# A change to a kernel

A Trainium2 kernel in Tile. Each change is traced through the code before it is run; then its result is given, and at the end why.

## The inputs

From the reference program:

~~~python
D_MODEL = 1024
BATCH = 1
SEQ = 512
DEPTH = 1
N_MEM = 256
D_FF = 2816
NORM_EPS = 1e-6
NEG_INF = -1e30
FORCE_SCORE = 1e4
NSA_HEADS = 8
NSA_GROUPS = 2
NSA_HPG = NSA_HEADS // NSA_GROUPS
NSA_HEAD_DIM = 64
CMP_BLOCK = 32
CMP_STRIDE = 16
CMP_HIDDEN = 256
SEL_BLOCK = 64
SEL_TOPK = 16
WINDOW = 512
WIN_QBLOCK = 128
SEL_QCHUNK = 16
REL_BUCKETS = 32
REL_MAX_DIST = 128
DN_HEADS = 4
DN_HEAD_DIM = 128
DN_CONV = 4
DN_CHUNK = 64
X_HEADS = 4
X_HEAD_DIM = 128
N_BRANCH = 3
NSA_Q = NSA_HEADS * NSA_HEAD_DIM
NSA_KV = NSA_GROUPS * NSA_HEAD_DIM
DN_W = DN_HEADS * DN_HEAD_DIM
X_W = X_HEADS * X_HEAD_DIM
IN_SPLITS = (NSA_Q, 6 * NSA_KV, 3 * NSA_HEADS, 3 * DN_W, DN_HEADS, DN_HEADS, DN_W, X_W)
IN_WIDTH = NSA_Q + 6 * NSA_KV + 3 * NSA_HEADS + 3 * DN_W + 2 * DN_HEADS + DN_W + X_W
kernel_name = "hybrid_nsa_deltanet_memory_macaron_block"
~~~

The reference program's inputs, by name, type and shape:

~~~text
x: float32 [1, 512, 1024]
mem: float32 [1, 256, 1024]
ffn1_pre_norm: float32 [1, 1024]
ffn1_w_gate: float32 [1, 1024, 2816]
ffn1_w_up: float32 [1, 1024, 2816]
ffn1_w_down: float32 [1, 2816, 1024]
ffn1_post_norm: float32 [1, 1024]
mix_pre_norm: float32 [1, 1024]
w_in: float32 [1, 1024, 3872]
cmp_pos_k: float32 [1, 32, 64]
cmp_pos_v: float32 [1, 32, 64]
cmp_k_w1: float32 [1, 2048, 256]
cmp_k_w2: float32 [1, 256, 64]
cmp_v_w1: float32 [1, 2048, 256]
cmp_v_w2: float32 [1, 256, 64]
rel_bias: float32 [32, 8]
dn_conv_w: float32 [1, 4, 1536]
dn_a_log: float32 [1, 4]
dn_dt_bias: float32 [1, 4]
dn_out_norm: float32 [1, 128]
mem_norm: float32 [1, 1024]
w_mem_kv: float32 [1, 1024, 1024]
w_branch_nsa: float32 [1, 512, 1024]
w_branch_dn: float32 [1, 512, 1024]
w_branch_mem: float32 [1, 512, 1024]
w_branch_gate: float32 [1, 1024, 3072]
w_out: float32 [1, 1024, 1024]
mix_post_norm: float32 [1, 1024]
ffn2_pre_norm: float32 [1, 1024]
ffn2_w_gate: float32 [1, 1024, 2816]
ffn2_w_up: float32 [1, 1024, 2816]
ffn2_w_down: float32 [1, 2816, 1024]
ffn2_post_norm: float32 [1, 1024]
~~~

## The kernel

This version passes the check below. Parts that the changes do not touch are left out, as marked.

~~~python
import contextlib
import math
import numpy as np
import concourse.bass as bass
import concourse.tile as tile
from concourse import mybir
from concourse._compat import with_exitstack
F32 = mybir.dt.float32
F32R = mybir.dt.float32r
BF16 = mybir.dt.bfloat16
I32 = mybir.dt.int32
AF = mybir.ActivationFunctionType
OP = mybir.AluOpType
AX = mybir.AxisListType
P = 128
D = 1024
KT = 8
TB = 4
SEQ = 512
NMEM = 256
DFF = 2816
FT = DFF // P
NH = 8
EPS = 1e-6
NEG = -1e30
RL, NJ = 640, 63
RC = RL + 16 * NJ
# ... lines 28 to 34 stand in the diff
        pool = lambda name, **k: ctx.enter_context(tc.tile_pool(name=name, **k))
        self.sp = pool("sp", bufs=2)
        self.cp = pool("cp", bufs=1)
        self.ring, self.ringi = None, 0
        self.nload, self.pool_every = 0, 0
        self.tp = pool("tp", bufs=2)
        self.wp = pool("wp", bufs=1)
        self.wx, self.nx = None, 0
        self.ps = pool("ps", bufs=1, space=bass.MemoryType.PSUM)
        self.dr = pool("dr", bufs=1, space=bass.MemoryType.DRAM)
        nc = self.nc
        wm = self.tp.tile([P, 512], BF16, tag="tmpb", bufs=2, name="wm")
# ... lines 47 to 50 left out
        pw = self.bank("o", "warm")
        for _ in range(PRM.get("warm", 10)):
            nc.tensor.matmul(pw, wm[:, :P], wm, start=True, stop=True)
        self.cst = self.cp.tile([P, C_END], F32, name="cst")
# ... lines 55 to 57 left out
        self.gpre = self.sp.tile([P, 4, KT], F32, name="gpre", bufs=1)
        self.msk = self.sp.tile([P, 9], F32, name="msk", bufs=1)
        nc.sync.dma_start(self.gpre, a["gains_pre"])
        self.x0 = x
# ... lines 62 to 64 left out
    BANKS = dict(mm=2, e=2, s=2, r=1, o=1)
    def mm(self, name="pmm"):
        return self.bank("mm", name)
    def bank4(self, i):
        return [self.bank(t, "acc_" + t) for t in (("mm", "mm", "o", "r"), ("e", "e", "s", "s"))[i]]
    def bank8(self):
        b = lambda t: self.bank(t, "acc_" + t)
        return [b("mm"), b("mm"), b("o"), b("r")], [b("e"), b("e"), b("s"), b("s")]
    WB, WX = (4, 3, 3), (2, 2, 1)
    def wload(self, src, n=512, lo=None):
        nc = self.nc
        wp, (r, h, l) = self.wp, self.WB
        self.nx += 1
        if self.wx is not None and self.nx % 3 == 0:
            wp, (r, h, l) = self.wx, self.WX
        ring = self.ring if self.ring and self.ringi >= 0 else (None, None)
        new = lambda i, tag, dt, bufs: wp.tile([P, n], dt, tag=tag, name=tag, bufs=bufs) if ring[i] is None else ring[i][:, self.ringi % KT]
        raw, hi = new(0, "wraw", F32, r), new(1, "whi", F32R, h)
        if lo is None:
            lo = wp.tile([P, n], F32R, tag="wlo", name="wlo", bufs=l)
        self.ringi += 1
        nc.sync.dma_start(raw, src)
        nc.scalar.copy(hi, raw)
        self.nload += 1
        eng = nc.gpsimd if self.pool_every and self.nload % self.pool_every == 0 else nc.vector
        eng.tensor_tensor(lo, raw, hi.bitcast(F32), op=OP.subtract)
        return hi, lo
    def wload2(self, src):
        return [self.wload(src[:, i * 512 : i * 512 + 512]) for i in range(2)]
    def mm3(self, out, lh, ll, rh, rl, first, last):
        t = self.nc.tensor
        t.matmul(out, lh, rh, start=first, stop=False)
        t.matmul(out, ll, rh, start=False, stop=False)
        t.matmul(out, lh, rl, start=False, stop=last)
    def split(self, hi, lo, src):
        self.nc.scalar.copy(hi, src)
        self.nc.vector.tensor_tensor(lo, src, hi.bitcast(F32), op=OP.subtract)
    def rsqrt(self, ss, n, scale, eps, name):
# ... lines 103 to 105 left out
        v.tensor_scalar(m, ss, float(scale), float(eps), op0=OP.mult, op1=OP.add)
# ... lines 107 to 116 left out
    def norm(self, xs, tbs, spread=False):
        nc = self.nc
        n = len(tbs)
        ss = self.sp.tile([P, n], F32, tag=f"ss{n}", name="ss")
# ... lines 121 to 130 left out
    def transp(self, xs, which, hi, lo, tbs, tags=("e",), ks=range(KT)):
# ... lines 132 to 142 left out
    def normT(self, xs, which, hi, lo, tbs, tags=("e",)):
        self.norm(xs, tbs)
        self.transp(xs, which, hi, lo, tbs, tags)
    def copy(self, eng, out, src):
        (self.nc.scalar.copy if eng == "s" else self.nc.vector.tensor_copy)(out, src)
# ... lines 148 to 152 left out
    def rowscale(self, xs, tbs, RB, engs, tag, after=None):
        nc = self.nc
        n = len(tbs)
        ss = self.sp.tile([P, n], F32, tag=f"ss{n}", name="ss")
# ... lines 157 to 170 left out
        nc.scalar.copy(RB[:, tbs[0] * P : tbs[0] * P + n * P], p)
    def sumsq(self, acc, s2, h, n):
        for i in range(n):
            jk = self.tp.tile([P, 512], BF16, tag="tmpa", bufs=2, name="junk")
            self.nc.scalar.activation(jk, acc[i], AF.Square, accum_out=s2[:, h, i : i + 1])
    def pn_tiles(self):
        return [self.cp.tile([P, 4, 512], F32, tag=t, name=t + "pn") for t in ("mth", "mtl")]
# ... lines 178 to 183 left out
    def postnorm(self, acc, x, gb, sc, tbs, store, tmp, pre=None, s2=None, last=False, spread=False, early=False):
# ... lines 185 to 187 left out
        if s2 is None:
            s2 = self.sp.tile([P, 2, n], F32, tag="s2", name="s2")
            self.sumsq(acc[0], s2, 0, n)
        else:
            s2 = s2[:, :, tbs[0] % s2.shape[2] :][:, :, :n]
        def gain(h):
            for i in range(n):
                if (h, i) not in pre:
                    t = pre[h, i] = tmp()
                    nc.vector.tensor_tensor(t, acc[h][i], gb[:, h], op=OP.mult)
        if last or early:
            gain(0)
        self.sumsq(acc[1], s2, 1, n)
        if early:
            gain(1)
        ss = self.sp.tile([P, n], F32, tag="ssp", name="ssp")
        nc.vector.tensor_tensor(ss, s2[:, 0], s2[:, 1], op=OP.add)
        if last:
            gain(1)
        r = self.rsqrt(ss, n, sc * sc / D, EPS, "rp")
# ... lines 208 to 211 left out
        for i, b in enumerate(tbs):
            for h in range(2):
                c = slice(h * 512, h * 512 + 512)
                if spread:
                    nc.scalar.activation(pre[h, i], pre[h, i], AF.Copy, scale=r[:, i : i + 1])
                    nc.gpsimd.tensor_tensor(x[b][:, c], x[b][:, c], pre[h, i], op=OP.add)
                else:
                    nc.vector.scalar_tensor_tensor(x[b][:, c], pre[h, i], r[:, i : i + 1], x[b][:, c], op0=OP.mult, op1=OP.add)
# ... lines 220 to 223 left out
    def ffn_tile(self, n, f, t, xh, xl, RB, H, banks=None, tags=("mm", "mm"), pre=None):
        nc = self.nc
        w = t.stop - t.start
        pg, pu = banks or (self.bank(tags[0], "pg")[:, :w], self.bank(tags[1], "pu")[:, :w])
        for i, (p, nm) in enumerate(((pg, "g"), (pu, "u"))):
            self.prod_fm(pre[i] if pre else self.wload2(self.a[f"ffn{n}_{nm}"][f]), xh, xl, t, p)
        sg = self.tp.tile([P, SEQ], F32, tag="tmpa", bufs=2, name="sg")[:, :w]
        nc.vector.tensor_tensor(sg, pg, RB[:, t], op=OP.mult)
        nc.scalar.activation(sg, sg, AF.Silu)
        nc.gpsimd.tensor_tensor(sg, sg, RB[:, t], op=OP.mult)
        nc.vector.tensor_tensor(H[:, f, t], sg, pu, op=OP.mult)
    OFFW = 48
    T_B11, T_B21, T_B22, T_T1, T_T2, T_T3, T_T4 = range(7)
    S_A11, S_A12, S_A22, S_S3, S_S1, S_S4, S_S2 = range(7)
    def fast_set(self, tiles):
# ... lines 239 to 276 stand in the diff
        q, s = X
        g, u = self.a[f"ffn{n}_g"][f], self.a[f"ffn{n}_u"][f]
        add = lambda *x: v.tensor_tensor(*x, op=OP.add)
        nc.sync.dma_start(q[:, 0], g[:, :512])
        nc.sync.dma_start(q[:, 3], u[:, :512])
        nc.sync.dma_start(q[:, 2], u[:, 512:])
        nc.sync.dma_start(q[:, 1], g[:, 512:])
        for i in range(3):
            nc.scalar.copy(hi[:, i], q[:, i])
        add(s, q[:, 3:4].to_broadcast([P, 2, 512]), q[:, 0:3:2])
        add(q[:, 3], s[:, 1], q[:, 0])
        v.tensor_tensor(lo[:, :3], q[:, :3], hi[:, :3].bitcast(F32), op=OP.subtract)
        add(q[:, 2], q[:, 3], q[:, 1])
        for i, (x, c) in enumerate(((s, slice(3, 5)), (q[:, 2:], slice(5, 7)))):
            for j in (1, 0) if i else (0, 1):
                nc.scalar.copy(hi[:, c.start + j], x[:, j])
            v.tensor_tensor(lo[:, c], x, hi[:, c].bitcast(F32), op=OP.subtract)
    def fast_tile(self, f, S, T, banks, s7, H):
        nc, v, te = self.nc, self.nc.vector, self.nc.tensor
        hi, lo = S
        a, q7, g, u = banks
        a, q7, u = a[:, :256], q7[:, :256], u[:, :256]
        def prod(out, w, t, start=False):
            th, tl = T[t]
            for k in range(4):
                c = slice(k * P, k * P + P)
                wh, wl = hi[:, w, c], lo[:, w, c]
                m = lambda x, y, **kw: te.matmul(out, x, y, skip_group_check=True, **kw)
                m(wh, th[:, k], start=start and k == 0, stop=False)
                m(wl, th[:, k], start=False, stop=False)
                m(wh, tl[:, k], start=False, stop=k == 3)
        prod(a, self.S_A11, self.T_B11, True)
        nc.scalar.activation(g[:, :256], a, AF.Copy, scale=-1.0)
        prod(q7, self.S_S3, self.T_T3, True)
        prod(a, self.S_S2, self.T_T2)
        nc.scalar.copy(u, a)
        prod(g[:, :256], self.S_A12, self.T_B21)
        nc.scalar.copy(s7, q7)
        prod(a, self.S_S1, self.T_T1)
        nc.scalar.activation(g[:, 256:], a, AF.Copy, scale=-1.0)
        prod(u, self.S_A22, self.T_T4)
        up = self.tp.tile([P, SEQ], F32, tag="tmpb", bufs=2, name="up")
        v.tensor_tensor(up[:, 256:], a, s7, op=OP.add)
        v.tensor_tensor(up[:, :256], u, s7, op=OP.add)
        prod(g[:, 256:], self.S_S4, self.T_B22)
# ... lines 322 to 348 stand in the diff
        n = 4 * len(ws)
        for k in range(n):
            wh, wl = ws[k // 4]
            c = slice((k % 4) * P, (k % 4) * P + P)
# ... lines 353 to 365 stand in the diff
            if step:
                step(k)
            for i in range(1 if k >= kts - lag else len(tbs)):
                mm(i, k)
        for i in range(1, len(tbs)):
            for k in range(kts - lag, kts):
                mm(i, k)
    def load_x(self, src, x=None, after=None, tbs=range(TB)):
        if x is None:
            ts = [self.tp.tile([P, 2, D], F32, tag=t, name=t, bufs=1) for t in ("xa", "xb")]
            x = [ts[b // 2][:, b % 2] for b in range(TB)]
        for b in tbs:
            i = self.nc.sync.dma_start(x[b], src[b * P : (b + 1) * P])
            if after is not None:
                self.order(i, after)
        return x
    def order(self, later, earlier):
        d = mybir.DependencyInfo(mybir.DependencyClass.NoSync, mybir.DependencyReason.DATA)
        self.tc.add_manual_dep(getattr(later, "ins", later), getattr(earlier, "ins", earlier).name, d, reason="order")
    def xt(self):
        return (self.cp.tile([P, KT, SEQ], F32R, tag="xth", name="xth"),
                self.cp.tile([P, KT, SEQ], F32R, tag="xtl", name="xtl"))
    def mem_norm(self):
        mh = self.cp.tile([P, KT, NMEM], F32R, tag="mth", name="mth")
        ml = self.cp.tile([P, KT, NMEM], F32R, tag="mtl", name="mtl")
        xm = self.tp.tile([P, 2, D], F32, tag="xa", name="xm", bufs=1)
# ... lines 392 to 394 left out
    def mem_k(self, h, mh, ml, d):
        p = self.prod_fm(self.wload2(self.a["mem_k"][h]), mh, ml, slice(0, NMEM))
        self.mem_out(p, d[0][:, h * NMEM : (h + 1) * NMEM])
    def mem_out(self, p, d):
        t = self.tp.tile([P, 512], F32, tag="tmpb", name="mkv", bufs=2)[:, : p.shape[1]]
        self.nc.scalar.copy(t, p)
        self.nc.sync.dma_start(d, t)
    def mem_v(self, mh, ml, d):
        pv = [self.mm("pmv0"), self.mm("pmv1")]
        for k in range(KT):
            wh, wl = self.wload(self.a["mem_v"][0, k])
            for b in range(2):
                t = slice(b * P, b * P + P)
                self.mm3(pv[b], mh[:, k, t], ml[:, k, t], wh, wl, k == 0, k == KT - 1)
        for b in range(2):
            self.mem_out(pv[b], d[1][:, b * 512 : (b + 1) * 512])
    def tm_prod(self, wname, n, uh, ul):
        ps = [self.bank(t, "ptm") for t in ("mm", "mm", "o", "r")]
        for k in range(KT):
            wh, wl = self.wload(self.a[wname][k], n)
            for b in range(TB):
                t = slice(b * P, b * P + P)
                self.mm3(ps[b][:, :n], uh[:, k, t], ul[:, k, t], wh, wl, k == 0, k == KT - 1)
        return ps
    def in_vs(self, uh, ul, mp, vt):
# ... lines 420 to 422 left out
        for b in range(TB):
            nc.scalar.copy(sm[:, b], ps[b][:, 256:288])
            nc.scalar.copy(vt[:, b], ps[b][:, :256])
# ... lines 426 to 432 left out
    def dn_scalars(self, sm, mp):
# ... lines 434 to 442 left out
        xa, na, mx, e, z, z2, pl = (t(s) for s in ("xa", "na", "mx", "spe", "spz", "spz2", "spp"))
# ... lines 444 to 447 left out
        v.tensor_scalar(mx, xa, 0.0, None, op0=OP.max)
# ... lines 449 to 492 left out
    def dn_head(self, h, s, y, sc, dp, d):
# ... lines 494 to 507 left out
        ss = dp.tile([P, TB], F32, tag="dss", name="dss", bufs=4)
# ... lines 509 to 520 left out
        T = (dp if s else self.da).tile(T4, F32, tag="qkT"[s::2], name="qkT"[s::2], bufs=4 if s else 1)
# ... lines 522 to 561 left out
        self.nc.vector.tensor_tensor(dst, p, dec, op=OP.mult)
    def dma(self, k):
        return getattr(self.nc, PRM.get("dma", {}).get(k, "sync"))
    def dn_subst(self, h, dp):
        nc, v, g = self.nc, self.nc.vector, self.nc.gpsimd
        NB = 16 * TB
# ... lines 568 to 571 left out
        B = self.da.tile([NB, 2, 16, 16], F32, tag="Bi", name="Bi", bufs=1)
# ... lines 573 to 598 left out
    def dn_level(self, h, k, st, dp):
# ... lines 600 to 607 left out
        for i in range(2):
            p = psb("s", "pt1")[:, :, :64]
            T1.append(dp.tile(T4, F32, tag="T1", name="T1", bufs=2))
# ... lines 611 to 634 left out
    def dn_states(self, h, n, st, nbg, dp, R):
# ... lines 636 to 639 left out
        ps, po, S = R["p"], R["o"], R["S"]
# ... lines 641 to 645 left out
        for i in range(2):
            te.matmul(ps[i][:, 1], st[h + i]["DT"][:, n], st[h + i]["vb"][:, n], start=True, stop=True)
            vns.append(dp.tile([P, P], F32, tag="vn", name="vn", bufs=4))
            (nc.scalar.copy if PRM.get("vnc", "s") == "s" else v.tensor_copy)(vns[i], ps[i][:, 1])
# ... lines 650 to 662 left out
    def dn_out(self, h, po, zg, oh, ol, dp):
        nc, v, te = self.nc, self.nc.vector, self.nc.tensor
        ss = dp.tile([P, 2, TB], F32, tag="oss", name="oss", bufs=2)
# ... lines 666 to 671 left out
            on = dp.tile(self.T4, F32, tag="on", name="on", bufs=2)
# ... lines 673 to 680 left out
    def bias_table(self, room):
        nc = self.nc
        rb = self.sp.tile([33, NH], F32, name="rb", bufs=1)
        nc.gpsimd.memset(rb[32:33], NEG)
        nc.sync.dma_start(rb[:32], self.a["rel_bias"])
        rw = room[:33, 8, :128].rearrange("p (h r) -> p h r", h=NH)
        nc.gpsimd.tensor_copy(rw, rb[:, :, None].to_broadcast([33, NH, 16]))
        dt = self.dr.tile([NH, self.RR, RL], F32, name="dtb")
        dc = self.dr.tile([NH, 16 * NJ], F32, name="dtc")
        n = self.RR // 16
        def part(i):
            o, w = ((0, RL), (RL, 16 * NJ))[i // 2]
            w = w // 2
            c = slice(i % 2 * w, i % 2 * w + w)
            oneh = room[:33, 2 * i, :w]
            nc.sync.dma_start(oneh, self.a["onehot"][:, o + c.start : o + c.stop])
            p = self.bank("or"[i % 2], "prb")[:, :w]
            nc.tensor.matmul(p, rw.rearrange("p h r -> p (h r)"), oneh, start=True, stop=True)
            rp = room[:, 2 * i + 1, :w]
            nc.vector.tensor_copy(rp, p)
            if i < 2:
                nc.sync.dma_start(dt[:, :, c].rearrange("h (r q) x -> (h r) q x", q=n), rp[:, None, :].to_broadcast([P, n, w]))
            else:
                nc.sync.dma_start(dc[:, c], rp[::16])
        return dt, dc, part
# ... lines 706 to 741 left out
            w = self.wp.tile([P, 2, 256], F32, tag="wraw", name="w1", bufs=self.WB[0])
# ... lines 743 to 747 left out
                nc.tensor.matmul(d["ph"][64 * which : 64 * which + 64], Xs[which][:, m].rearrange("p g c -> p (g c)"),
                                 w1[which][:, k], start=m == 0, stop=m == 15)
# ... lines 750 to 849 left out
    def nsa_pt(self, Pm, ap_):
        nc, v, te = self.nc, self.nc.vector, self.nc.tensor
        PT = ap_.tile([P, 1280], F32, tag="PT", name="PT", bufs=2)
        for bank, kbs in enumerate(((0,), (1, 3), (2,))):
# ... lines 854 to 859 left out
            dst = PT[:, bank * 512 : bank * 512 + o]
            (nc.scalar.copy if PRM.get("ptc", "svs")[bank] == "s" else v.tensor_copy)(dst, pt[:, :o])
# ... lines 862 to 870 left out
    def mem_soft(self, h, pr, mq, kT, PT, ap_):
# ... lines 872 to 891 left out
        nc.scalar.copy(PT[:, :, pr * 256 : pr * 256 + 256], pt.rearrange("p (k q) -> p k q", k=2))
    def mem_pv(self, h, PT, vt, oh, ol):
# ... lines 894 to 896 left out
        self.split(oh[:, h], ol[:, h], p)
    def merge_tile(self, br, j, uh, ul, oh, ol, mg, first):
        nc, v = self.nc, self.nc.vector
        pg = self.prod_fm(self.wload2(self.a["w_gate"][br * 8 + j]), uh, ul)
        t = self.tp.tile([P, SEQ], F32, tag="tmpa", bufs=2, name="tg")
        nc.scalar.activation(t, pg, AF.Tanh, scale=0.5)
        pp = self.prod_fm([self.wload(self.a["w_br"][br, j])], oh, ol)
        if first:
            return v.scalar_tensor_tensor(mg[:, j], t, 1.0, pp, op0=OP.add, op1=OP.mult)
        t2 = self.tp.tile([P, SEQ], F32, tag="tmpb", bufs=2, name="tg2")
        v.scalar_tensor_tensor(t2, t, 1.0, pp, op0=OP.add, op1=OP.mult)
        return nc.gpsimd.tensor_tensor(mg[:, j], mg[:, j], t2, op=OP.add)
    def tasks(self, task, order, pool0="", key=""):
        for t in order:
            off = PRM.get("off" + key, {}).get(t, 0)
            self.pool_every = PRM.get("pool" + key, {}).get(t, 2 if pool0 and t[0] not in pool0 else 0)
            with contextlib.ExitStack() as x:
                if off:
                    x.enter_context(self.tc.high_priority(offset=off))
                task[t[0]](*map(int, t[1:]))
    def run(self):
# ... lines 918 to 920 left out
        with tc.tile_pool(name="f1", bufs=1) as fp, contextlib.ExitStack() as x1:
            x = self.x0
            xh, xl = self.xt()
            RB = self.cp.tile([P, SEQ], F32, name="RB")
            H = fp.tile([P, FT, SEQ], F32, name="H")
            pre, last = {0: [], 1: []}, {}
            def feat(i, k):
                last[i] = self.transp(x, 0, xh, xl, (2 * i, 2 * i + 1), PRM["t0"], (2 * k, 2 * k + 1))
            def tile(f, i, tags):
                t = slice(256 * i, 256 * i + 256) if i < 2 else slice(0, 512)
                self.ffn_tile(1, f, t, xh, xl, RB, H, None, (("mm", "mm"), ("o", "r"))[tags], None if f or i else pre)
            def consts():
                nc.sync.dma_start(self.cst[:, P:], a["consts"][:, P:])
                nc.sync.dma_start(self.msk, a["masks"])
            task = {
                "t": feat,
                "w": lambda i, c: pre[i].append(self.wload(a["ffn1_" + "gu"[i]][0][:, c * 512 : c * 512 + 512])),
                "x": lambda: self.load_x(a["x"], x, tbs=(2, 3)),
                "c": consts,
# ... lines 940 to 961 stand in the diff
            dmkv = self.dr.tile([2, P, 1024], F32, name="dmkv")
            uh, ul = self.xt()
            gb = self.post_gain("ffn1_post", 0.5, dw)
            def post(b):
                i = b // 2
                tbs = (b,) if i else (0, 1)
                self.postnorm([h[b % 2 : b % 2 + len(tbs)] for h in acc[i]], x, gb, 1.0, tbs, dx1, tmp, early=i)
            def down(i):
                nonlocal x
                def step(k):
                    self.hsplit(H, Hh, Hl, k, slice(256 * i, 256 * i + 256))
                    if k == 4 and not i:
                        mem.extend(self.mem_norm())
                for h in range(2):
                    if not h:
                        b4 = self.bank4(i)
                        acc.append([b4[:2], b4[2:]])
                    self.down_half(Hh, Hl, "ffn1_d", FT, (2 * i, 2 * i + 1), acc[i][h], h, lor if i and h else (), None if h else step, 256 * i)
                if not i:
                    x = self.load_x(a["x"])
            task = {
                "d": down,
                "p": post,
                "n": lambda i: self.norm(x, (2 * i, 2 * i + 1), bool(PRM.get("sp1", 0) >> i & 1)),
                "t": lambda i: self.transp(x, 1, uh, ul, (2 * i, 2 * i + 1), (("mm", "r"), ("e", "s"))[i]),
# ... lines 987 to 989 left out
            self.tasks(task, PRM["order0"], key="0")
            self.pool_every = 0
        self.wx = None
        with tc.tile_pool(name="mx", bufs=1) as mp:
            big = self.tp.tile([P, 2 * D], F32, tag="xb", name="big", bufs=1)
            zg = self.tp.tile([P, TB, 4, P], F32, tag="xa", name="zg", bufs=1)
            odh = self.cp.tile([P, 4, SEQ], F32R, tag="mth", name="odh")
            odl = self.cp.tile([P, 4, SEQ], F32R, tag="mtl", name="odl")
# ... lines 998 to 1001 left out
            def proj(dst, w, scale=1.0):
                p = self.prod_fm(self.wload2(w), uh, ul)
                nc.scalar.activation(dst, p, AF.Copy, scale=scale)
            with tc.tile_pool(name="cm", bufs=1) as cmp_, tc.tile_pool(name="da", bufs=1) as self.da, tc.tile_pool(name="dn", bufs=1) as dp:
                st, ys, Xs, R, E, sc = [{} for _ in range(4)], {}, {}, [{}, {}], {}, []
# ... lines 1007 to 1010 left out
                task = {
# ... lines 1012 to 1016 left out
                    "h": lambda h, s: self.dn_head(h, s, ys[h, s], sc, dp, st[h]),
                    "r": lambda h: self.dn_rows(h, sc, st[h]),
                    "l": lambda h: self.dn_lt(h, st[h], dp),
                    "k": lambda h: self.dn_qk(h, st[h], dp),
                    "b": lambda i: R[i].update(Dc=self.dn_subst(2 * i, dp)),
                    "e": lambda i: self.dn_double(2 * i, st, R[i]["Dc"], dp),
                    "d": lambda i, k: self.dn_level(2 * i, k, st, dp),
                    "s": lambda i, n: self.dn_states(2 * i, n, st, sc[3], dp, R[i]),
# ... lines 1025 to 1027 left out
                    "f": lambda: E.update(kv=self.compress(E["ph"], cmp_, mp)),
                    "q": lambda i: proj(qT[i], a["w_q"][i], 0.125),
                }
                self.tasks(task, PRM["order"])
# ... lines 1032 to 1034 left out
            with tc.tile_pool(name="at", bufs=1) as ap_:
                ap_.tile([P, PAD], F32, name="pad")
                mg = ap_.tile([P, KT, SEQ], F32, name="mg")
                onh = ap_.tile([P, 4, SEQ], F32R, name="onh")
                onl = ap_.tile([P, 4, SEQ], F32R, name="onl")
                with tc.tile_pool(name="at2", bufs=1) as a2:
# ... lines 1041 to 1043 left out
                    self.qa = self.tp.tile([P, 4, SEQ], F32R, tag="xa", name="qa", bufs=1)
# ... lines 1045 to 1048 left out
                    def bias_cmp():
                        E["CB"] = self.cmp_bias(dc, big[:, 1024 : 1024 + 448].rearrange("p (h m) -> p h m", h=NH), a2)
# ... lines 1051 to 1054 left out
                    def pv(i, br):
                        if br == 0:
                            E["po"] = self.bank("o", "po")
                        self.nsa_pv(i, br, E["po"], [E.pop(("P", i, br, g)) for g in range(2)], vt)
                    def out(i):
                        q = slice(64 * (i % 2), 64 * (i % 2) + 64)
                        te = nc.tensor
                        te.matmul(E["po"], vbd[q], PTc[q, i // 2], start=False, stop=True, skip_group_check=True)
                        self.split(onh[:, i], onl[:, i], E["po"])
# ... lines 1064 to 1070 left out
                    def mem_o(h):
                        if not om:
                            om.extend(self.cp.tile([P, 4, SEQ], F32R, tag=t, name="o" + t) for t in ("mth", "mtl"))
                        self.mem_pv(h, E["A", h], mvt, *om)
                    def merge(br, j):
                        src = ((onh, onl), (odh, odl), om)[br]
                        E["mark"] = self.merge_tile(br, j, uh, ul, *src, mg, j not in done)
                        done.add(j)
                    task = {
                        "K": lambda br: E.update({("K", br): self.k_stack(br, uh, ul, a2)}),
                        "M": merge, "B": bias_cmp, "L": load_mem,
# ... lines 1082 to 1087 left out
                    self.tasks(task, PRM["order2"], "M")
                    mark = E["mark"]
                    self.pool_every = 0
                with tc.tile_pool(name="mo", bufs=1) as ap2:
                    self.tap("mg", mg)
                    mgh = ap2.tile([P, KT, SEQ], F32R, name="mgh")
                    mgl = ap2.tile([P, KT, SEQ], F32R, name="mgl")
                    x = self.load_x(dx1, after=mark)
                    self.ring = (ap2.tile([P, KT, SEQ], F32, name="woraw"), None)
                    b4, c4 = self.bank8()
                    accs = [[b4[:2], b4[2:]], [c4[:2], c4[2:]]]
                    pres = iter([t[:, i] for t in self.pn_tiles() for i in range(4)])
# ... lines 1100 to 1106 stand in the diff
                        E["s", i] = self.sp.tile([P, 2, 2], F32, tag="s2", name="s2")
                        self.sumsq(accs[i][0], E["s", i], 0, 2)
                    def post(i):
                        t = (2 * i, 2 * i + 1)
                        self.postnorm(accs[i], x, E["gb"], 0.5, t, dx2, lambda: next(pres), E.get(("pre", i)), E.get(("s", i)))
                    task = {
                        "s": lambda j: self.split(mgh[:, j], mgl[:, j], mg[:, j]),
                        "d": down, "g": gain, "q": sums, "p": post,
                        "n": lambda i: self.rowscale(x, (2 * i, 2 * i + 1), RB, (PRM.get("sp3", 0) >> i & 1,) * 2, PRM["t3"][i][0]),
                        "t": lambda i: self.transp(x, 3, xh, xl, (2 * i, 2 * i + 1), PRM["t3"][i]),
                    }
                    self.tasks(task, PRM["order3"], key="3")
                    self.ring = None
                    self.pool_every = 0
        with tc.tile_pool(name="f2", bufs=1) as fp, contextlib.ExitStack() as x1:
# ... lines 1122 to 1136 stand in the diff
            self.ringi = -6
            parts = (((0, 1), [b4[:2], b4[2:]]), ((2, 3), [c4[:2], c4[2:]]))
            lor = dw.tile([P, 3, 512], F32R, name="lor")
            lor = [lor[:, i] for i in range(3)]
            lo4 = self.cp.tile([P, 4, 512], F32R, tag="mtl", name="lo4")
            lor += [lo4[:, i] for i in range(4)]
            for tbs, acc in parts:
                for h in range(2):
                    t0 = tbs[0] * P
                    step = (lambda k: self.hsplit(H, Hh, Hl, k, slice(t0, t0 + 256))) if h == 0 else None
                    self.down_half(Hh, Hl, "ffn2_d", FT, tbs, acc[h], h, lor if h and t0 else (), step, t0)
            gb = self.post_gain("ffn2_post", 0.5, dw)
            pre = self.cp.tile([P, 4, 512], F32, tag="mth", name="pre")
            pre = iter([pre[:, i % 4] for i in range(8)])
            tmp = lambda: next(pre)
            (tbs, acc), (_, c) = parts
            self.postnorm(acc, x, gb, 1.0, tbs, self.out, tmp, last=True)
            for i in range(2):
                self.postnorm([c[0][i : i + 1], c[1][i : i + 1]], x, gb, 1.0, (2 + i,), self.out, tmp, last=True, spread=i == 0)
def host_layout(i):
# ... lines 1157 to 1171 left out
    a["gains_pre"] = np.stack([g.reshape(KT, P).T for g in pre], axis=1)
# ... lines 1173 to 1177 left out
    vs = np.concatenate([kv[:, 3], kv[:, 5], w_in[:, 1280:1304], w_in[:, 2844:2848], w_in[:, 2840:2844]], axis=1)
    a["w_vs"] = vs.reshape(KT, P, 288)
# ... lines 1180 to 1187 left out
    a["w_br"] = wb.reshape(3, 4, P, KT, P).transpose(0, 3, 2, 1, 4).reshape(3, KT, P, 512)
    a["w_out"] = wB(i["w_out"][0])
# ... lines 1190 to 1193 left out
    a["cmp_pos"] = np.stack([i[f"cmp_pos_{s}"][0].reshape(16, P).T for s in "kv"])
# ... lines 1195 to 1234 left out
        if TAPS is None or (TAPS and name not in TAPS):
# ... lines 1236 to 1242 left out
~~~

## The check

Each version is built for the chip and then run in the instruction-level simulator with its race detector on. The run must end, and the outputs must be finite and agree with the reference within bounds. A version can fail by a data race, a semaphore race, a deadlock, NaN or inf, wrong values, a read of memory that it has not written, or a refusal by the build. The simulator fills memory that was never written with NaN and refuses most reads of bytes that still belong to an earlier tile. Tile gives a tile its slot at its first write; tiles of one tag take their slots in the order in which the code first writes them, while other ready work may be reordered; a deadlock over slots is found when the kernel is built. The race detector takes semaphore waits and drains, with what follows from them, as order. Queue order serves between TensorE's matmuls and transposes, except in the row-tile case below; on another engine it does not order a compute instruction's write after an earlier compute instruction's read, whatever the distance. It also counts as data races, when nothing orders them, two engines on one PSUM bank and 32-partition quadrant, reads included; two matmuls from different row tiles of one tiling mode into one bank and quadrant; and two Pool instructions in which different Q7 cores both read or both write the same 16 partitions, the cores being counted from each operand's start partition. A wait on an engine's compute instruction covers its earlier compute instructions. Most reads of SBUF or PSUM bytes last written under another tensor's name are refused, padding included.

## Change 1, to the kernel above

~~~diff
--- before.py
+++ after.py
@@ -28,7 +28,7 @@
 C_ID, C_TRI, C_NEG, C_LVL, C_EYE, C_END = 0, 128, 256, 384, 768, 1024
 M_BM, M_HB = 0, 8
 PAD = 88
-PRM = {'order': ['i', 'a', 'w', 'c01', 'h01', 'c00', 'c10', 'c02', 'r0', 'h00', 'h02', 'c12', 'k0', 'h10', 'c22', 'l0', 'c11', 'h11', 'h12', 'r1', 'z', 'k1', 'c21', 'l1', 'h22', 'b0', 'c20', 'h21', 'e0', 'r2', 'h20', 'c32', 'd00', 'l2', 'c31', 'h31', 'k2', 'r3', 'c30', 'd01', 'l3', 'b1', 'd02', 'x0', 's00', 'e1', 'd10', 'h32', 'x1', 'd11', 'h30', 's01', 's02', 's03', 'q0', 'p0', 'o0', 'k3', 'p1', 'q3', 'p2', 'p3', 'd12', 's10', 'p4', 'q1', 'p5', 's11', 'p6', 'p7', 's12', 'q2', 'f', 's13', 'o1'], 'dma': {'l': 'sync', 'b': 'sync', 'd': 'scalar', 'c': 'sync', 'r': 'sync'}, 'off': {'h31': 400, 'h00': 20, 'r1': 50, 'h32': 50, 'h11': 200, 'h12': 200, 'd10': 100, 'A01': 100, 'A10': 100, 'A11': 100, 'A20': 100, 'A31': 100, 'A21': 200, 'x0': 20, 'x1': 20, 'C2': 50, 'L': 200, 'S310': 400, 'S001': 20, 'S311': 400, 'A30': 100, 'r0': 400, 'd02': 20, 's11': 50, 'V20': 400, 'l3': 100, 'q1': 20, 'f': 400, 'l1': 20, 'h20': 100, 'h22': 100, 'r3': 50, 'P010': 100, 'y': 100, 'h02': 50, 'S101': 20, 'A00': 100, 'Q0': 50, 'Q1': 50, 'Q2': 50, 'Q3': 50, 'P110': 400, 'V31': 50, 'd01': 200, 'o0': 400, 'p0': 50, 'p1': 50, 'p2': 50, 'p4': 50, 'p5': 50, 'p6': 50, 'p7': 50, 'b1': 20, 'h01': 100, 'M15': 20, 'P201': 400, 'e0': 100, 'e1': 100, 'o1': 20, 'q0': 50, 'q2': 20, 'h21': 20, 'd11': 50, 'p3': 50}, 'ph': 'e', 'po': 'ss', 'xpd': (0, 1, 2), 'order2': ['K1', 'K0', 'B', 'M10', 'C3', 'Q0', 'C0', 'Q1', 'S000', 'S001', 'P001', 'C1', 'P000', 'S010', 'C2', 'S011', 'V00', 'P010', 'S100', 'P011', 'S110', 'Q2', 'V01', 'P100', 'S101', 'W0', 'P101', 'S111', 'Q3', 'M12', 'V10', 'P110', 'S200', 'P111', 'S210', 'V11', 'P200', 'M14', 'S201', 'M15', 'P201', 'S211', 'W1', 'V20', 'P210', 'M11', 'P211', 'V21', 'S301', 'S300', 'W2', 'P301', 'S311', 'P300', 'L', 'M13', 'S310', 'G0', 'V30', 'P310', 'G2', 'M16', 'P311', 'V31', 'W3', 'A00', 'M00', 'M17', 'A01', 'G1', 'U0', 'A10', 'M05', 'A11', 'G3', 'A30', 'A31', 'U1', 'U3', 'M03', 'A20', 'A21', 'U2', 'M07', 'M22', 'M02', 'M20', 'M24', 'M06', 'M27', 'M21', 'M01', 'M26', 'M23', 'M04', 'M25'], 'order0': ['d0', 'p0', 'n0', 't0', 'd1', 'k2', 'k0', 'p2', 'p3', 'k1', 'n1', 'v', 'k3', 't1'], 'order3': ['s2', 's3', 's7', 's6', 's1', 's5', 's0', 's4', 'd01', 'd00', 'g', 'p0', 'd10', 'n0', 't0', 'd11', 'p1', 'n1', 't1'], 't3': (('mm', 'r'), ('e', 's')), 'pool': {'W2': 2, 's13': 3, 'k0': 0, 'k1': 0, 'k2': 0, 'k3': 2, 'p3': 1, 'C0': 0, 'C1': 0, 'C2': 0, 'C3': 2, 'S310': 0, 'L': 3, 'd11': 3, 'p0': 1, 'p1': 1, 'p2': 1, 'p4': 2, 'p5': 1, 'p6': 1, 'p7': 1, 'S311': 0, 'h01': 0, 'h00': 0, 'h02': 0, 'h10': 0, 'h11': 0, 'h12': 0, 'h22': 0, 'h21': 0, 'h20': 0, 'h31': 0, 'h30': 3, 'h32': 0, 'i': 2, 'P011': 2, 'c21': 0, 'd01': 2, 'S000': 0, 'S001': 0, 'S010': 0, 'S011': 0, 'S100': 0, 'S101': 0, 'S110': 0, 'S111': 0, 'S200': 0, 'S201': 0, 'S210': 0, 'S211': 0, 'S300': 0, 'S301': 0, 'M24': 2, 'G2': 2, 'A01': 0, 'M10': 2, 'M15': 2, 'M12': 2, 'M14': 2, 'M13': 2, 'M17': 2, 'M11': 2, 'M16': 2, 'M23': 0, 'M27': 3, 'M01': 2, 'M00': 2, 'M03': 0, 'M07': 2, 'M06': 0, 'M22': 2, 'M04': 2, 'M20': 2, 'M26': 3, 'M02': 0, 'M21': 2, 'M25': 2, 'M05': 2, 'c11': 1, 'o1': 3, 'P000': 2, 'P001': 1, 'P010': 2, 'P100': 2, 'P101': 2, 'P110': 2, 'P111': 2, 'P200': 2, 'P201': 2, 'P210': 2, 'P211': 2, 'P301': 0, 'P300': 2, 'P310': 2, 'P311': 2, 'c12': 0, 'b1': 1, 'x0': 0, 'x1': 0, 'V21': 0, 'c30': 0, 'c01': 0, 'c02': 0, 'c00': 0, 'c10': 0, 'c22': 0, 'c20': 0, 'c31': 0, 'c32': 0, 's01': 3, 'A31': 0, 'd12': 0, 'y': 2, 'G0': 2, 'G1': 2, 'G3': 2, 'U3': 0, 'W3': 2, 'r1': 2, 's12': 3, 'U2': 0, 'Q0': 2, 'Q1': 2, 'Q2': 2, 'Q3': 1, 's00': 3, 's02': 2, 's03': 3, 's10': 3, 's11': 3, 'e1': 2, 'd00': 1, 'U0': 0, 'U1': 0, 'l2': 0}, 'pool3': {'d00': 3, 'd01': 3, 'd10': 3, 'd11': 3, 'p1': 2, 't1': 3, 't0': 3, 's5': 2, 's7': 2, 's1': 2, 's0': 2, 's3': 2, 's6': 2, 's2': 2, 's4': 2, 'q0': 1}, 'pool0': {}, 'off0': {'p3': 20, 'n1': 50, 't1': 100}, 'off3': {'s1': 20, 's5': 200, 'g': 200, 't0': 400}, 'tt': ('e', 's'), 'order_s': ['t00', 'w10', 'w00', 't01', 't02', 'w01', 't03', 'w11', 'R0', 'F000', 'x', 't13', 'F101', 't10', 't11', 'F200', 't12', 'R1', 'c', 'F110', 'F211', 'F011'], 't0': ('e', 's'), 'rs': ((0, 1), (0, 0)), 'ra': (1, 1), 'warm': 8, 'pools': {'F000': 0, 'F101': 2, 'F200': 2, 'F011': 2, 'F110': 2, 'F211': 2, 'w10': 0, 'w11': 0, 't00': 0, 't01': 0, 't02': 0, 't03': 0, 't13': 0, 't10': 0, 't11': 0, 't12': 0, 'w00': 0, 'w01': 0}, 'ptc': 'vvs', 'cva': 'v', 'offs': {'t13': 100, 'R1': 400}, 'vnc': 's', 'sp3': 0, 'hsc': 'vv', 'sf2': 4, 'psc': 'vvvv', 'sp1': 0, 'vbs': 'v', 't1c': 'vs'}
+PRM = {'order': ['i', 'a', 'w', 'c01', 'h01', 'c00', 'c10', 'c02', 'r0', 'h00', 'h02', 'c12', 'k0', 'h10', 'c22', 'l0', 'c11', 'h11', 'h12', 'r1', 'z', 'k1', 'c21', 'l1', 'h22', 'b0', 'c20', 'h21', 'e0', 'r2', 'h20', 'c32', 'l2', 'c31', 'd00', 'h31', 'k2', 'r3', 'c30', 'd01', 'l3', 'b1', 'd02', 'x0', 's00', 'e1', 'd10', 'h32', 'x1', 'd11', 'h30', 's01', 's02', 's03', 'q0', 'p0', 'o0', 'k3', 'p1', 'q3', 'p2', 'p3', 'd12', 's10', 'p4', 'q1', 'p5', 's11', 'p6', 'p7', 's12', 'q2', 'f', 's13', 'o1'], 'dma': {'l': 'sync', 'b': 'sync', 'd': 'scalar', 'c': 'sync', 'r': 'sync'}, 'off': {'h31': 400, 'h00': 20, 'r1': 50, 'h32': 50, 'h11': 200, 'h12': 200, 'd10': 100, 'A01': 100, 'A10': 100, 'A11': 100, 'A20': 100, 'A31': 100, 'A21': 200, 'x0': 20, 'x1': 20, 'C2': 50, 'L': 200, 'S310': 400, 'S001': 20, 'S311': 400, 'A30': 100, 'r0': 400, 'd02': 20, 's11': 50, 'V20': 400, 'l3': 100, 'q1': 20, 'f': 400, 'l1': 20, 'h20': 100, 'h22': 100, 'r3': 50, 'P010': 100, 'y': 100, 'h02': 50, 'S101': 20, 'A00': 100, 'Q0': 50, 'Q1': 50, 'Q2': 50, 'Q3': 50, 'P110': 400, 'V31': 50, 'd01': 200, 'o0': 400, 'p0': 50, 'p1': 50, 'p2': 50, 'p4': 50, 'p5': 50, 'p6': 50, 'p7': 50, 'b1': 20, 'h01': 100, 'M15': 20, 'P201': 400, 'e0': 100, 'e1': 100, 'o1': 20, 'q0': 50, 'q2': 20, 'h21': 20, 'd11': 50, 'p3': 50}, 'ph': 'e', 'po': 'ss', 'xpd': (0, 1, 2), 'order2': ['K1', 'K0', 'B', 'M10', 'C3', 'Q0', 'C0', 'Q1', 'S000', 'S001', 'P001', 'C1', 'P000', 'S010', 'C2', 'S011', 'V00', 'P010', 'S100', 'P011', 'S110', 'Q2', 'V01', 'P100', 'S101', 'W0', 'P101', 'S111', 'Q3', 'M12', 'V10', 'P110', 'S200', 'P111', 'S210', 'V11', 'P200', 'M14', 'S201', 'M15', 'P201', 'S211', 'W1', 'V20', 'P210', 'M11', 'P211', 'V21', 'S301', 'S300', 'W2', 'P301', 'S311', 'P300', 'L', 'M13', 'S310', 'G0', 'V30', 'P310', 'G2', 'M16', 'P311', 'V31', 'W3', 'A00', 'M00', 'M17', 'A01', 'G1', 'U0', 'A10', 'M05', 'A11', 'G3', 'A30', 'A31', 'U1', 'U3', 'M03', 'A20', 'A21', 'U2', 'M07', 'M22', 'M02', 'M20', 'M24', 'M06', 'M27', 'M21', 'M01', 'M26', 'M23', 'M04', 'M25'], 'order0': ['d0', 'p0', 'n0', 't0', 'd1', 'k2', 'k0', 'p2', 'p3', 'k1', 'n1', 'v', 'k3', 't1'], 'order3': ['s2', 's3', 's7', 's6', 's1', 's5', 's0', 's4', 'd01', 'd00', 'g', 'p0', 'd10', 'n0', 't0', 'd11', 'p1', 'n1', 't1'], 't3': (('mm', 'r'), ('e', 's')), 'pool': {'W2': 2, 's13': 3, 'k0': 0, 'k1': 0, 'k2': 0, 'k3': 2, 'p3': 1, 'C0': 0, 'C1': 0, 'C2': 0, 'C3': 2, 'S310': 0, 'L': 3, 'd11': 3, 'p0': 1, 'p1': 1, 'p2': 1, 'p4': 2, 'p5': 1, 'p6': 1, 'p7': 1, 'S311': 0, 'h01': 0, 'h00': 0, 'h02': 0, 'h10': 0, 'h11': 0, 'h12': 0, 'h22': 0, 'h21': 0, 'h20': 0, 'h31': 0, 'h30': 3, 'h32': 0, 'i': 2, 'P011': 2, 'c21': 0, 'd01': 2, 'S000': 0, 'S001': 0, 'S010': 0, 'S011': 0, 'S100': 0, 'S101': 0, 'S110': 0, 'S111': 0, 'S200': 0, 'S201': 0, 'S210': 0, 'S211': 0, 'S300': 0, 'S301': 0, 'M24': 2, 'G2': 2, 'A01': 0, 'M10': 2, 'M15': 2, 'M12': 2, 'M14': 2, 'M13': 2, 'M17': 2, 'M11': 2, 'M16': 2, 'M23': 0, 'M27': 3, 'M01': 2, 'M00': 2, 'M03': 0, 'M07': 2, 'M06': 0, 'M22': 2, 'M04': 2, 'M20': 2, 'M26': 3, 'M02': 0, 'M21': 2, 'M25': 2, 'M05': 2, 'c11': 1, 'o1': 3, 'P000': 2, 'P001': 1, 'P010': 2, 'P100': 2, 'P101': 2, 'P110': 2, 'P111': 2, 'P200': 2, 'P201': 2, 'P210': 2, 'P211': 2, 'P301': 0, 'P300': 2, 'P310': 2, 'P311': 2, 'c12': 0, 'b1': 1, 'x0': 0, 'x1': 0, 'V21': 0, 'c30': 0, 'c01': 0, 'c02': 0, 'c00': 0, 'c10': 0, 'c22': 0, 'c20': 0, 'c31': 0, 'c32': 0, 's01': 3, 'A31': 0, 'd12': 0, 'y': 2, 'G0': 2, 'G1': 2, 'G3': 2, 'U3': 0, 'W3': 2, 'r1': 2, 's12': 3, 'U2': 0, 'Q0': 2, 'Q1': 2, 'Q2': 2, 'Q3': 1, 's00': 3, 's02': 2, 's03': 3, 's10': 3, 's11': 3, 'e1': 2, 'd00': 1, 'U0': 0, 'U1': 0, 'l2': 0}, 'pool3': {'d00': 3, 'd01': 3, 'd10': 3, 'd11': 3, 'p1': 2, 't1': 3, 't0': 3, 's5': 2, 's7': 2, 's1': 2, 's0': 2, 's3': 2, 's6': 2, 's2': 2, 's4': 2, 'q0': 1}, 'pool0': {}, 'off0': {'p3': 20, 'n1': 50, 't1': 100}, 'off3': {'s1': 20, 's5': 200, 'g': 200, 't0': 400}, 'tt': ('e', 's'), 'order_s': ['t00', 'w10', 'w00', 't01', 't02', 'w01', 't03', 'w11', 'R0', 'F000', 'x', 't13', 'F101', 't10', 't11', 'F200', 't12', 'R1', 'c', 'F110', 'b0', 'F211', 'b1', 'F011', 'b2', 'b3'], 't0': ('e', 's'), 'rs': ((0, 1), (0, 0)), 'ra': (1, 1), 'warm': 8, 'pools': {'F000': 0, 'F101': 2, 'F200': 2, 'F011': 2, 'F110': 2, 'F211': 2, 'w10': 0, 'w11': 0, 't00': 0, 't01': 0, 't02': 0, 't03': 0, 't13': 0, 't10': 0, 't11': 0, 't12': 0, 'w00': 0, 'w01': 0}, 'ptc': 'vvs', 'cva': 'v', 'offs': {'t13': 100, 'R1': 400}, 'vnc': 's', 'sp3': 0, 'hsc': 'vv', 'sf2': 4, 'psc': 'vvvv', 'sp1': 0, 'vbs': 'v', 't1c': 'vs'}
 class Body:
     def __init__(self, ctx, tc, a, out, tap):
         self.tc, self.nc, self.a, self.out, self.tap = tc, tc.nc, a, out, tap
@@ -239,38 +239,42 @@
         n, o = 7 * 512, self.OFFW
         h, l = tiles if len(tiles) > 1 else (tiles[0], tiles[0][:, n:])
         return [x[:, o : o + n].rearrange("p (q c) -> p q c", q=7) for x in (h, l)]
-    def fast_tokens(self, xh, xl, RB, hi, lo, room):
+    def fast_tokens(self, xh, xl, RB, room):
         nc, v = self.nc, self.nc.vector
         T4 = [P, 4, 256]
         b11, b21, b22, t1, t2, t3, t4, b12 = f = [room[:, 2 * i : 2 * i + 2].rearrange("p a (b t) -> p (a b) t", t=256) for i in range(8)]
         def quarter(dst, i, j, neg=False):
             c = (slice(None), slice(4 * i, 4 * i + 4), slice(256 * j, 256 * j + 256))
-            nc.gpsimd.tensor_tensor(dst, xh[c].bitcast(F32), xl[c].bitcast(F32), op=OP.add)
+            v.tensor_tensor(dst, xh[c].bitcast(F32), xl[c].bitcast(F32), op=OP.add)
             rb = RB[:, None, 256 * j : 256 * j + 256].to_broadcast(T4)
             if neg:
                 v.scalar_tensor_tensor(dst, dst, -1.0, rb, op0=OP.mult, op1=OP.mult)
             else:
                 v.tensor_tensor(dst, dst, rb, op=OP.mult)
-        def split(i):
-            nc.scalar.copy(hi[:, i], f[i])
-            v.tensor_tensor(lo[i], f[i], hi[:, i].bitcast(F32), op=OP.subtract)
-        def one():
-            quarter(b12, 0, 1)
-            quarter(b11, 0, 0, True)
-            v.tensor_tensor(t1, b12, b11, op=OP.add)
-            quarter(b22, 1, 1)
-            v.tensor_tensor(t3, b12, b22, op=OP.subtract)
-            quarter(b21, 1, 0)
-        def two():
-            split(0)
-            v.tensor_tensor(t2, b22, t1, op=OP.subtract)
-            split(5)
-            v.tensor_tensor(t4, b21, t2, op=OP.subtract)
-            split(4)
-        def three():
-            for i in (1, 3, 6, 2):
-                split(i)
-        return [[(hi[:, i], lo[i]) for i in range(7)], one, two, three]
+        def split(*js):
+            for i in js:
+                nc.scalar.copy(self.thi[:, i], f[i])
+                v.tensor_tensor(self.tlo[i], f[i], self.thi[:, i].bitcast(F32), op=OP.subtract)
+        def step(k):
+            if k < 4:
+                quarter((b11, b21, b12, b22)[k], k % 2, k // 2, k == 0)
+            elif k == 4:
+                v.tensor_tensor(t1, b12, b11, op=OP.add)
+                v.tensor_tensor(t3, b12, b22, op=OP.subtract)
+            elif k == 5:
+                v.tensor_tensor(t2, b22, t1, op=OP.subtract)
+                v.tensor_tensor(t4, b21, t2, op=OP.subtract)
+            else:
+                split(*((0, 5), (4, 1, 3), (6, 2))[k - 6])
+        return step
+    def fast_homes(self, st):
+        self.sets = [self.fast_set([st.tile([P, 2 * 7 * 512 + 64], F32R, name="fset")])]
+        self.quads = [st.tile([P, 4, 512], F32, name=f"fq{i}") for i in range(2)]
+        self.sums = st.tile([P, 2, 512], F32, name="fs")
+        self.s7 = [st.tile([P, 256], F32, name=f"s7{i}") for i in range(2)]
+        self.thi = st.tile([P, 7, 4, 256], F32R, name="thi")
+        lo = [p.tile([P, 2, 4, 256], F32R, tag=t, name="t" + t, bufs=1) for p, t in ((self.tp, "xa"), (self.tp, "xb"), (self.cp, "mth"), (self.cp, "mtl"))]
+        self.tlo = [lo[i // 2][:, i % 2] for i in range(7)]
     def fast_load(self, n, f, S, X):
         nc, v = self.nc, self.nc.vector
         hi, lo = S
@@ -322,27 +326,21 @@
         sg = self.tp.tile([P, SEQ], F32, tag="tmpa", bufs=2, name="sg")
         nc.scalar.activation(sg, g, AF.Silu)
         v.tensor_tensor(H[:, f], sg, up, op=OP.mult)
-    def fast_phase(self, n, f0, xh, xl, RB, H, st):
-        sets = [self.fast_set([st.tile([P, 2 * 7 * 512 + 64], F32R, name="fset")])]
-        hi = st.tile([P, 7, 4, 256], F32R, name="thi")
-        quads = [st.tile([P, 4, 512], F32, name=f"fq{i}") for i in range(2)]
-        sums = st.tile([P, 2, 512], F32, name="fs")
-        s7 = [st.tile([P, 256], F32, name=f"s7{i}") for i in range(2)]
-        lo = [p.tile([P, 2, 4, 256], F32R, tag=t, name="t" + t, bufs=1) for p, t in ((self.tp, "xa"), (self.tp, "xb"), (self.cp, "mth"), (self.cp, "mtl"))]
-        T, *steps = self.fast_tokens(xh, xl, RB, hi, [lo[i // 2][:, i % 2] for i in range(7)], H[:, FT - 16 :])
-        steps[0]()
+    def fast_phase(self, n, f0, xh, xl, RB, H, step):
         banks = [[self.bank(t, "s" + t) for t in ("mm", "r" if i else "o", "e", "s")] for i in range(2)]
         for i in range(2):
             self.ffn_tile(n, f0 + i, slice(0, SEQ), xh, xl, RB, H, banks[i][2:])
-            steps[1 + i]()
-        self.fast_load(n, f0 + 2, sets[0], (quads[0], sums))
-        sets.append(self.fast_set([self.cp.tile([P, KT * SEQ], F32R, tag=g, name="f" + g) for g in ("xth", "xtl")]))
-        self.fast_load(n, f0 + 3, sets[1], (quads[1], sums))
+            if not i:
+                step(8)
+        self.fast_load(n, f0 + 2, self.sets[0], (self.quads[0], self.sums))
+        self.sets.append(self.fast_set([self.cp.tile([P, KT * SEQ], F32R, tag=g, name="f" + g) for g in ("xth", "xtl")]))
+        self.fast_load(n, f0 + 3, self.sets[1], (self.quads[1], self.sums))
+        T = [(self.thi[:, i], self.tlo[i]) for i in range(7)]
         for f in range(f0 + 2, FT):
             i = f % 2
-            self.fast_tile(f, sets[i], T, banks[i], s7[i], H)
+            self.fast_tile(f, self.sets[i], T, banks[i], self.s7[i], H)
             if f + 2 < FT:
-                self.fast_load(n, f + 2, sets[i], (quads[i], sums))
+                self.fast_load(n, f + 2, self.sets[i], (self.quads[i], self.sums))
     def prod_fm(self, ws, xh, xl, t=slice(0, 512), p=None):
         if p is None:
             p = self.mm("pfm")[:, : t.stop - t.start]
@@ -353,13 +351,13 @@
             self.mm3(p, wh[:, c], wl[:, c], xh[:, k, t], xl[:, k, t], k == 0, k == n - 1)
         return p
     def hsplit(self, H, Hh, Hl, k, t):
-        self.split(Hh[:, k], Hl[:, k], H[:, k, t])
+        self.split(Hh[:, k], Hl[k], H[:, k, t])
     def down_half(self, Hh, Hl, wname, kts, tbs, acc, h, lor=(), step=None, t0=0):
         lag = len(lor) and len(lor) + 1
         ws = {}
         def mm(i, k):
             t = slice(tbs[i] * P - t0, tbs[i] * P - t0 + P)
-            self.mm3(acc[i], Hh[:, k, t], Hl[:, k, t], *ws[k], k == 0, k == kts - 1)
+            self.mm3(acc[i], Hh[:, k, t], Hl[k][:, t], *ws[k], k == 0, k == kts - 1)
         for k in range(kts):
             lo = lor[k - kts + lag - 1] if k > kts - lag else None
             ws[k] = self.wload(self.a[wname][h, k], lo=lo)
@@ -940,22 +938,30 @@
                 "R": lambda i: self.rowscale(x, (2 * i, 2 * i + 1), RB, PRM["rs"][i], "es"[i], PRM["ra"][i] and last.get(i)),
                 "F": tile,
             }
-            with tc.tile_pool(name="wx0", bufs=1) as self.wx:
+            with tc.tile_pool(name="wx0", bufs=1) as self.wx, tc.tile_pool(name="rm", bufs=1) as st:
+                dt, dc, part = self.bias_table(st.tile([P, 9, SEQ], F32, name="room"))
+                step = task["b"] = self.fast_tokens(xh, xl, RB, H[:, FT - 16 :])
                 self.tasks(task, PRM["order_s"], key="s")
                 self.pool_every = 0
-                f0 = int(max(t[1] for t in PRM["order_s"] if t[0] == "F")) + 1
-                dt, dc, part = self.bias_table(H[:, 6:])
-                for i in range(4):
-                    part(i)
-                while f0 % 2:
-                    tile(f0, 2, 0)
-                    f0 += 1
+                part(0)
+                part(1)
+                tile(3, 2, 0)
+                step(4)
+                part(2)
+                part(3)
+                tile(4, 2, 0)
+                step(5)
             self.wx = None
             with tc.tile_pool(name="st1", bufs=1) as st:
-                self.fast_phase(1, f0, xh, xl, RB, H, st)
+                self.fast_homes(st)
+                step(6)
+                tile(5, 2, 0)
+                step(7)
+                self.fast_phase(1, 6, xh, xl, RB, H, step)
+            self.wx = x1.enter_context(tc.tile_pool(name="wx1", bufs=1))
             dw = x1.enter_context(tc.tile_pool(name="dw1", bufs=1))
-            self.wx = x1.enter_context(tc.tile_pool(name="wx1", bufs=1))
-            Hh, Hl = (dw.tile([P, FT, 256], F32R, name="H" + c) for c in "hl")
+            Hh, *Hl = (dw.tile([P, n, 256], F32R, name="H") for n in (FT, FT // 2, FT // 2))
+            Hl = [x[:, k] for x in Hl for k in range(FT // 2)]
             mem, acc = [], []
             lor = [dw.tile([P, 512], F32R, tag="lor", name="lor", bufs=3) for _ in range(3)]
             tmp = lambda: self.tp.tile([P, 512], F32, tag="tmpb", bufs=2, name="pn")
@@ -1100,7 +1106,7 @@
                     xh, xl = self.xt()
                     E = {}
                     def down(i, h):
-                        self.down_half(mgh, mgl, "w_out", KT, (2 * i, 2 * i + 1), accs[i][h], h)
+                        self.down_half(mgh, [mgl[:, k] for k in range(KT)], "w_out", KT, (2 * i, 2 * i + 1), accs[i][h], h)
                     def gain():
                         E["gb"] = self.post_gain("mix_post", 1.0, ap2)
                     def sums(i):
@@ -1122,15 +1128,28 @@
             H = fp.tile([P, FT, SEQ], F32, name="H")
             n = PRM["sf2"]
             with tc.tile_pool(name="wx2", bufs=1) as self.wx:
-                for t in (slice(0, 256), slice(256, 512)):
+                step = self.fast_tokens(xh, xl, RB, H[:, FT - 16 :])
+                for i, t in enumerate((slice(0, 256), slice(256, 512))):
                     for f in range(n):
                         self.ffn_tile(2, f, t, xh, xl, RB, H, None, ("o", "r") if f % 2 else ("mm", "mm"))
+                        if i and f > 1:
+                            step(f - 2)
+                step(2)
+                step(3)
+                self.ffn_tile(2, 4, slice(0, SEQ), xh, xl, RB, H)
+                step(4)
             self.wx = None
             with tc.tile_pool(name="st2", bufs=1) as st:
-                self.fast_phase(2, n, xh, xl, RB, H, st)
+                step(5)
+                self.fast_homes(st)
+                step(6)
+                self.ffn_tile(2, 5, slice(0, SEQ), xh, xl, RB, H)
+                step(7)
+                self.fast_phase(2, 6, xh, xl, RB, H, step)
+            self.wx = x1.enter_context(tc.tile_pool(name="wx3", bufs=1))
             dw = x1.enter_context(tc.tile_pool(name="dw2", bufs=1))
-            self.wx = x1.enter_context(tc.tile_pool(name="wx3", bufs=1))
-            Hh, Hl = (dw.tile([P, FT, 256], F32R, name="H" + c) for c in "hl")
+            Hh, *Hl = (dw.tile([P, n, 256], F32R, name="H") for n in (FT, FT // 2, FT // 2))
+            Hl = [x[:, k] for x in Hl for k in range(FT // 2)]
             x = self.load_x(dx2)
             b4, c4 = self.bank8()
             self.ring = (self.cp.tile([P, KT, SEQ], F32, tag="xth", name="ringr"), self.cp.tile([P, KT, SEQ], F32R, tag="xtl", name="ringh"))
~~~

### Trace

**Step 1. Inventory, in diff order.**
- PRM: in `order`, `'d00'` moves from before `'l2'` to after `'c31'`. `order_s` gains `'b0'`..`'b3'`.
- `fast_tokens`: returns one `step(k)`, k = 0..8. The add in `quarter` moves from GpSimd to VectorE. Splits go to `self.thi` and `self.tlo`.
- `fast_homes`: new. It makes fset, fq0/1, fs, s70/1 and thi in `st`, and lo tiles on tags xa, xb, mth, mtl.
- `fast_phase`: takes `step`, runs `step(8)` after its first tile, and uses `self.sets` and the rest.
- `hsplit`, `down_half`: `Hl` is now a list indexed by k.
- First FFN: pool `rm` with a 9×512 `room`; tiles 3, 4, 5 interleaved with parts and steps; fast phase from 6; `wx1` opened before `dw1`; `Hh, *Hl` made by one generator.
- w_out: passes a list of `mgl[:, k]`.

**Step 2. Does each quarter get the right operands?** `quarter((b11, b21, b12, b22)[k], k % 2, k // 2, k == 0)` gives k=0: b11 (0,0,neg); k=1: b21 (1,0); k=2: b12 (0,1); k=3: b22 (1,1). The removed calls were `quarter(b11, 0, 0, True)`, `quarter(b21, 1, 0)`, `quarter(b12, 0, 1)`, `quarter(b22, 1, 1)`. They are identical. Then t1 = b12+b11 and t3 = b12−b22 at step 4, and t2 = b22−t1 and t4 = b21−t2 at step 5. Every input exists by then.

**Step 3. Are xh, xl and RB written before `b0`?** `order_s` has t00..t03, R0, t10..t13, R1, then c, F110, b0. `rowscale` writes `RB[:, tbs[0] * P : ...]`: R0 columns 0..255, R1 columns 256..511. Both come before b0. In the second FFN, step(0) and step(1) run in the second token half, after `order3` has run n1 and t1. The VectorE add has two SBUF tensor inputs starting at partition 0, so the quadrant hazard does not arise, and it is an ordinary fp32 operation.

**Step 4. Does a tile in H overwrite live room?** room = H[:, 6:22]: b11 6–7, b21 8–9, b22 10–11, t1 12–13, t2 14–15, t3 16–17, t4 18–19, b12 20–21. Tiles 3, 4, 5 write H 3..5, outside it. In the fast phase, `ffn_tile(n, f0 + i)` with f0=6 writes H 6, and i=1 writes H 7, which is b11. b11 was used at step 4 and split at `(0, 5)`, step 6, before either. Step 7 splits 4, 1, 3. Step 8 splits 6 (t4, 18–19) and 2 (b22, 10–11), still intact after tile 6. The first fast tile is f=8, with all seven splits already traced. b12 is not split and was last read at step 4. This closes.

**Step 5. Fast loop indices.** f runs 8..21. Set 0 is loaded with 8 and set 1 with 9; f % 2 picks them correctly. The last prefetch is at f=19, loading 21. `sets[1]` takes tags xth and xtl, first written after both plain tiles' reads in program order. `T` pairs `self.thi[:, i]` with `self.tlo[i]` in the order of T_B11..T_T4.

**Step 6. Bias table room.** It uses index 8 for `rw`, and 2i and 2i+1 for i=0..3, so at most 7. Nine rows suffice. Widths are 320 and 504, both within 512. The room is 18432 B. With wx0 (five 2048 B slots, 10240 B) this is well below what st1 takes (fset alone is 28928 B, thi 28672 B). Each part writes its own rows before reading them.

**Step 7. tp and cp homes.** The first write to each of xa, xb, mth and mtl is a VectorE subtract in steps 6..8. The earlier x on xa and xb was last read by transp and rowscale, earlier in code. No old holder depends on the new tiles.

**Step 8. Hl as a list.** `[x[:, k] for x in Hl for k in range(FT // 2)]` gives 2×11 = 22 entries of [P, 256]. `Hl[k][:, t]` is [P, 128], the shape `Hl[:, k, t]` had. The `mgl` list has 8 entries of [P, 512], and t runs 0..255 with t0 = 0 for pair 0; for pair 1, tbs 2 and 3 select 256..511. Indices hold.

**Step 9. Which slots do `Hh` and the two `Hl` tiles get?** The line is `Hh, *Hl = (dw.tile([P, n, 256], F32R, name="H") for n in (FT, FT // 2, FT // 2))`. The removed line used `name="H" + c`, giving "Hh" and "Hl". Now all three have the name "H", no `tag=` and no `bufs=`, in pool `dw1` with `bufs=1`. A tile without a tag or `offset=` takes its name as tag, and tiles of one tag share `bufs` slots. Other code fits this: `quads` and `s7` number their names in a comprehension, and the repeated `lor` tiles carry `tag="lor"` with `bufs=3`. So three tiles have one slot.

**Step 10. Can they take turns in one slot?** At k=0, `hsplit` runs `self.split(Hh[:, k], Hl[k], H[:, k, t])`. `nc.scalar.copy(hi, src)` first writes Hh, which takes the slot. The subtract then first writes the lower tile of k=0, which needs the same slot and must wait for Hh's release. That release depends on all accessors of Hh, among them `mm(i, 0)` and every matmul up to k=21, again in half h=1. `mm3(acc[i], Hh[:, k, t], Hl[k][:, t], ...)` at k=0 reads the lower tile. The subtract itself also reads `hi`, which is Hh. So Hh's release waits for a write that waits for Hh's release: a cycle on every schedule. At k=11 the third tile would meet the same cycle.

**Step 11. Remaining places.** `wx1` before `dw1` only changes placement, and both close with x1 in reverse. The `dw2` line repeats the fault. The `d00` move keeps it after `e0`; the bodies of `dn_lt` and the compress tasks are left out, so their tag order cannot be followed.

**Step 12. Weighing.** Token arithmetic, room lifetime and bias rows all hold. The one fault is the shared name "H" over a single slot in `dw1`, certain if the default tag follows the name. It should be found as a slot deadlock when the first down projection is scheduled, during the build. The remaining doubt is that default rule for a tile given an explicit name.

Verdict before the run: it deadlocks (chance of passing: 17 in 100).

### Result

The version deadlocked.

~~~text
DeadlockException: Deadlock detected!
Tile whi_2897 (needed by I-2900, InstTensorCopy from kernel.py::87) is waiting for a slot of tag 'whi' (without tag= or offset=, a tile's tag is its name) of pool 'wp' (bufs=3); all of that tag's slots are held by whi_2776, whi_2790, whi_2818.
Tile wraw_2980 (needed by I-2983, InstDMACopy from kernel.py::86) is waiting for a slot of tag 'wraw' (without tag= or offset=, a tile's tag is its name) of pool 'wp' (bufs=4); all of that tag's slots are held by wraw_2896, wraw_2924, wraw_2938, wraw_2966.
Tile H_2746 (needed by I-2768, InstTensorTensor from kernel.py::101) is waiting for a slot of tag 'H' (without tag= or offset=, a tile's tag is its name) of pool 'dw1' (bufs=1); all of that tag's slots are held by H_2745.
Tile wlo_2805 (needed by I-2808, InstTensorTensor from kernel.py::90) is waiting for a slot of tag 'wlo' (without tag= or offset=, a tile's tag is its name) of pool 'wx1' (bufs=1); all of that tag's slots are held by wlo_2763.
Tile wraw_2952 (needed by I-2955, InstDMACopy from kernel.py::86) is waiting for a slot of tag 'wraw' (without tag= or offset=, a tile's tag is its name) of pool 'wx1' (bufs=2); all of that tag's slots are held by wraw_2803, wraw_2910.
Tile big_4458 (needed by I-6787, InstDMACopy from kernel.py::715) is waiting for a slot of tag 'xb' of pool 'tp' (bufs=1); all of that tag's slots are held by xb_3399.
Tile whi_2911 (needed by I-2914, InstTensorCopy from kernel.py::87) is waiting for a slot of tag 'whi' (without tag= or offset=, a tile's tag is its name) of pool 'wx1' (bufs=2); all of that tag's slots are held by whi_2762, whi_2804.
If the tiles on a line above must be live at the same time, raise bufs= for their tag or give some of them another tag.
  line 1258, in kernel: with tile.TileContext(nc) as tc:
~~~

## Trying a fix

Steps 9 and 10 found it: H_2746 is the lower tile that the subtract I-2768 first writes, H_2745 is `Hh`, holding the only slot of tag 'H' in 'dw1'. Each tile needs its own tag; the `dw2` line of step 11 needs the same.

~~~diff
--- before.py
+++ after.py
@@ -961,5 +961,5 @@
             self.wx = x1.enter_context(tc.tile_pool(name="wx1", bufs=1))
             dw = x1.enter_context(tc.tile_pool(name="dw1", bufs=1))
-            Hh, *Hl = (dw.tile([P, n, 256], F32R, name="H") for n in (FT, FT // 2, FT // 2))
+            Hh, *Hl = (dw.tile([P, n, 256], F32R, name="H" + c) for c, n in (("h", FT), ("l", FT // 2), ("m", FT // 2)))
             Hl = [x[:, k] for x in Hl for k in range(FT // 2)]
             mem, acc = [], []
@@ -1149,5 +1149,5 @@
             self.wx = x1.enter_context(tc.tile_pool(name="wx3", bufs=1))
             dw = x1.enter_context(tc.tile_pool(name="dw2", bufs=1))
-            Hh, *Hl = (dw.tile([P, n, 256], F32R, name="H") for n in (FT, FT // 2, FT // 2))
+            Hh, *Hl = (dw.tile([P, n, 256], F32R, name="H" + c) for c, n in (("h", FT), ("l", FT // 2), ("m", FT // 2)))
             Hl = [x[:, k] for x in Hl for k in range(FT // 2)]
             x = self.load_x(dx2)
~~~

Tags 'Hh', 'Hl' and 'Hm' give three slots, so the subtract no longer waits for `Hh`. They take 22528 + 11264 + 11264 = 45056 B per partition, the same total as the two tiles before the change, though one slot of 22528 B becomes three. The remaining risk is a fault hidden behind the deadlock, such as the moved `d00` or the placement of the pools; both look likely to hold. Chance of passing: 86 in 100.

The patched version passed the check.

The pass confirms that three tags break the cycle, and the moved `d00` and the placement of the pools pass the check as well; the patched version was not run on a chip. "so the subtract no longer waits for `Hh`" is too broad: it still reads `hi`, so it waits for the copy, but not for the release. The patch cures the fault and gives up nothing of the change. No run tested the `dw2` hunk alone.

## Why change 1 failed

Before the change `name="H" + c` gave "Hh" and "Hl", hence one slot each even with `bufs=1`. The waits on `whi`, `wraw`, `wlo` and `big` are likely consequences of the cycle; the passing run shows no separate fault behind them.

On a chip. The build stops while the instructions are being ordered, so no program exists and nothing reaches a chip.

The trace in hindsight. Steps 9 and 10 decided it, and they hold. Step 12 left open whether the default tag follows an explicit name; the message settles that it does. Step 11's second fault, "The `dw2` line repeats the fault", follows by the same rule, but the message does not reach that pool, and the patched version gives those tiles separate names too. Step 11's `d00` move rested on left-out lines, the binding of task `c31` among them (the printed lines bind `compress` to `f`); the patched version keeps the move and passes.

To carry over. When several tiles of one pool must be live at the same time, check that their tags differ, or that `bufs` covers those that share one; without `tag=` or `offset=` the tag is the name.
